# A change to a kernel

A Trainium2 kernel in Tile for eight cores. Each change is traced through the code before it is run; then its result is given, and at the end why.

## The inputs

From the reference program:

~~~python
D_MODEL = 1024
BATCH = 1
SEQ = 512
DEPTH = 1
D_MIX = D_MODEL
POOL_WIDTH = D_MIX // 4
POOL_WINDOWS = (2, 4, 8, 16)
POOL_GROUP = POOL_WIDTH // len(POOL_WINDOWS)
ATT_WIDTH = D_MIX - POOL_WIDTH
HEAD_DIM = 64
N_ATT_HEADS = ATT_WIDTH // HEAD_DIM
DILATED_GROUPS = ((128, 1), (512, 4), (2048, 16))
ATT_BLOCK = 128
N_BUCKETS = 32
MAX_DISTANCE = 2048
N_EXPERTS = 32
TOP_K = 4
D_FF = D_MODEL
SWIGLU_LIMIT = 7.0
SWIGLU_ALPHA = 1.702
MOE_BLOCK = 128
RMS_EPS = 1e-5
NEG_INF = -1e30
kernel_name = 'hybrid_pool_dilated_attn_moe'
_drawn_inputs = setup_float32
def setup_float32(seed: int = 0) -> dict:
    key = jax.random.key(0)
    ks = jax.random.split(key, 16)
    f32 = jnp.float32
    n_in = POOL_WIDTH + 3 * ATT_WIDTH
    nrm = lambda k, shape, scale: jax.random.normal(k, shape, f32) * scale
    return {
        'x': jax.random.normal(ks[0], (BATCH, SEQ, D_MODEL), f32),
        'norm1_g': 1.0 + nrm(ks[1], (DEPTH, D_MODEL), 0.05),
        'w_in': nrm(ks[2], (DEPTH, D_MODEL, n_in), D_MODEL ** -0.5),
        'pool_w': nrm(ks[3], (DEPTH, len(POOL_WINDOWS), POOL_GROUP, POOL_GROUP), POOL_GROUP ** -0.5),
        'pool_scale': 1.0 + nrm(ks[4], (DEPTH, POOL_WIDTH), 0.1),
        'rel_bias': nrm(ks[5], (N_BUCKETS, N_ATT_HEADS), 0.5),
        'w_out': nrm(ks[6], (DEPTH, D_MIX, D_MODEL), D_MIX ** -0.5),
        'norm2_g': 1.0 + nrm(ks[7], (DEPTH, D_MODEL), 0.05),
        'router_w': nrm(ks[8], (DEPTH, D_MODEL, N_EXPERTS), D_MODEL ** -0.5),
        'router_b': nrm(ks[9], (DEPTH, N_EXPERTS), 0.01),
        'w_gate_up': nrm(ks[10], (DEPTH, N_EXPERTS, D_MODEL, 2 * D_FF), D_MODEL ** -0.5),
        'b_gate_up': nrm(ks[11], (DEPTH, N_EXPERTS, 2 * D_FF), 0.02),
        'w_down': nrm(ks[12], (DEPTH, N_EXPERTS, D_FF, D_MODEL), D_FF ** -0.5),
        'b_down': nrm(ks[13], (DEPTH, N_EXPERTS, D_MODEL), 0.02),
        'final_g': 1.0 + nrm(ks[14], (D_MODEL,), 0.05),
    }
def setup_float32(seed=0):
    import zlib
    import numpy as np
    out = dict(_drawn_inputs(seed))
    spreads = {}
    factors = {'b_gate_up': 5.538, 'b_down': 6.299}
    for name, (base, spread) in spreads.items():
        noise = np.random.default_rng([zlib.crc32(name.encode()), seed]).standard_normal(out[name].shape)
        drawn = base * np.exp(spread * noise) if base else spread * noise
        out[name] = __import__('jax').numpy.asarray(drawn.astype(out[name].dtype))
    for name, factor in factors.items():
        out[name] = (out[name] * factor).astype(out[name].dtype)
    return out
def setup_inputs():
    return {k: jnp.asarray(v).astype(jnp.bfloat16) for k, v in setup_float32(0).items()}
~~~

## The kernel

This version passes the check below.

~~~python
import math
from contextlib import ExitStack
import ml_dtypes
import numpy as np
import concourse.bass as bass
import concourse.tile as tile
from concourse import mybir
from concourse.kernels.custom_comms.operand import get_peer_info
from concourse.libnrt import ArmIdentity
BF = mybir.dt.bfloat16
F32 = mybir.dt.float32
HF = mybir.dt.float16
ALU = mybir.AluOpType
ACT = mybir.ActivationFunctionType
AX = mybir.AxisListType
G8 = [list(range(8))]
CORES = ("core_a", "core_b", "hbm")
CAP = 96
EPS = 1e-5
NEG = -30000.0
WBUFS = 13
DEPTH = 4
N0, N1 = 18, 22
BUCKET_STARTS = [*range(16), 16, 22, 30, 40, 54, 73, 99, 134, 182, 246, 332, 450]
def input_shard_spec():
    return {
        "w_gate_up": (None, CORES, None, None),
        "b_gate_up": (None, CORES, None),
        "w_down": (None, CORES, None, None),
    }
def _bf(a):
    return np.asarray(a, np.float32).astype(ml_dtypes.bfloat16)
def _bias_rows():
    m = np.zeros((34, 640), np.float32)
    for j in range(639):
        delta = 511 - j
        if delta < 0:
            m[32, j] = NEG
            continue
        bucket = max(b for b, s in enumerate(BUCKET_STARTS) if s <= delta)
        m[bucket, j] = 1.0
        mult = (delta <= 128) + (delta % 4 == 0) + (delta % 16 == 0)
        if mult == 0:
            m[32, j] = NEG
        else:
            hi = float(_bf(math.log(mult)))
            m[32, j] = hi
            m[33, j] = math.log(mult) - hi
    return _bf(m)
def _pool_bands():
    out = np.zeros((8, 128, 3, 128), np.float32)
    for c in range(8):
        w = (2, 4, 8, 16)[c // 2]
        for s in range(128):
            for t in range(128):
                if 0 <= t - s < w:
                    out[c, s, 0, t] = 1.0 / min(t + 1, w)
                    out[c, s, 1, t] = 1.0 / w
                if t == s:
                    out[c, s, 0, t] -= 1.0
                    out[c, s, 1, t] -= 1.0
                if t + 128 - s < w:
                    out[c, s, 2, t] = 1.0 / w
    return _bf(out)
def _const_bf():
    eye = np.eye(128, dtype=np.float32)
    tri = np.zeros((128, 128), np.float32)
    one = np.zeros((128, 128), np.float32)
    for k in range(64):
        one[k, :] = 1.0
        for m in range(128):
            tri[k, m] = 1.0 if k < m % 64 else 0.0
    iota = np.broadcast_to(np.arange(1, CAP + 1, dtype=np.float32)[None], (128, CAP))
    return _bf(np.concatenate([eye, eye[::-1], tri, one, iota], axis=1))
def kernel(tc, ins, outs):
    with ExitStack() as es:
        _Kernel(tc, ins, outs, es).run()
class _Kernel:
    def __init__(self, tc, ins, outs, es):
        self.tc, self.nc, self.ins, self.out = tc, tc.nc, ins, outs[0]
        self.pool = es.enter_context(tc.sbuf_pool(name="main", bufs=1))
        self.wp = es.enter_context(tc.sbuf_pool(name="wts", bufs=1))
        self.psp = es.enter_context(tc.psum_pool(name="ps", bufs=1))
        self.drp = es.enter_context(tc.tile_pool(name="dr", bufs=1, space=bass.MemoryType.DRAM))
    def T(self, shape, dt, name, **kw):
        return self.pool.tile(shape, dt, name=name, **kw)
    def PS(self, dt=F32, last=False):
        return self.psp.tile([128, 512 if dt == F32 else 1024], dt, tag="pl" if last else "ps", bufs=1 if last else 7, name="ps")
    def run(self):
        with self.tc.manual_schedule(engines={mybir.EngineType.PE, mybir.EngineType.SP, mybir.EngineType.Pool}):
            self.body()
    def exchange(self, dst, src, **pattern):
        tc = self.tc
        with tc.collective(replica_groups=G8, shared_outs=[dst], sems=1) as cc:
            (s0,) = cc.sems
            inc = cc.remote_dma_broadcast_einops(dst, src, remote_sem=s0, **pattern)
            cc.wait_inc(s0, inc, acquire=[dst])
    def stream(self):
        ins = self.ins
        for i in range(16):
            e, j = divmod(i, 4)
            t = self.gu[e, j] = self.wp.tile([128, 8, 2, 256], BF, tag="w", bufs=WBUFS, name="gu")
            src = ins["w_gate_up"][0, e].rearrange("(k p) c -> p k c", p=128)
            for g in range(2):
                for kh in range(2):
                    yield self.wdma(t[:, 4 * kh:4 * kh + 4, g, :], src[:, 4 * kh:4 * kh + 4, g * 1024 + 256 * j:g * 1024 + 256 * j + 256])
        for i in range(8):
            q, e2 = divmod(i, 2)
            t = self.wp.tile([128, 2, 8, 256], BF, tag="w", bufs=WBUFS, name="wd")
            for ee in range(2):
                e = 2 * e2 + ee
                self.wd[q, e] = t[:, ee]
                src = ins["w_down"][0, e].rearrange("(f p) c -> p f c", p=128)
                for fh in range(2):
                    yield self.wdma(t[:, ee, 4 * fh:4 * fh + 4, :], src[:, 4 * fh:4 * fh + 4, q * 256:(q + 1) * 256])
    def weights(self, upto, after=None):
        while len(self.wq) < upto and next(self.wgen, None) is not None:
            if after is not None:
                self.dep(self.wq[-1], after.ins, "turn")
                after = None
    def dep(self, later, earlier, reason):
        self.tc.add_manual_dep(later, earlier.name, mybir.DependencyInfo(mybir.DependencyClass.Sync, mybir.DependencyReason.DATA), reason=reason)
    def wdma(self, dst, src):
        d = self.nc.sync.dma_start(out=dst, in_=src)
        if len(self.wq) >= DEPTH:
            self.dep(d.ins, self.wq[-DEPTH], "pace")
        self.wq.append(d.ins)
        return d
    def body(self):
        tc, nc, ins, out = self.tc, self.nc, self.ins, self.out
        T, PS = self.T, self.PS
        PE, DVE, SC, POOL, SP = nc.tensor, nc.vector, nc.scalar, nc.gpsimd, nc.sync
        self.gu, self.wd, self.wq, self.wgen = {}, {}, [], self.stream()
        SLOW = dict(allow_slow_non_contiguous=True)
        cbf_d = nc.inline_tensor(_const_bf(), name="cbf")
        oh_d = nc.inline_tensor(_bias_rows(), name="onehot")
        band_d = nc.inline_tensor(_pool_bands(), name="bands")
        def ids(eng):
            pid = eng.partition_id()
            grp = eng.snap(pid // 2)
            odd = eng.snap(pid % 2)
            return pid, grp, odd, eng.snap(grp * 3 + odd * 2), eng.snap(grp * 3 + 1)
        wz = T([128, 512], BF, "wz")
        DVE.memset(wz[:], 0.0)
        mhalf = T([128, 1], F32, "mhalf")
        POOL.memset(mhalf[:], -0.5)
        onesf = T([128, 128], F32, "onesf")
        POOL.memset(onesf[:], 1.0)
        lw = T([34, 2], BF, "lw")
        DVE.memset(lw[:], 1.0)
        cbf = T([128, 128 * 4 + CAP], BF, "cbf_s")
        SC.dma_start(out=cbf[:], in_=cbf_d[:, :])
        rowsb = T([8, 128], BF, "rowsb")
        SC.dma_start(out=rowsb[0:8, :], in_=ins["norm1_g"][0].rearrange("(k p) -> k p", p=128))
        xall = T([128, 4, 1024], BF, "xall", tag="s2")
        for i in range(4):
            SP.dma_start(out=xall[:, i, :], in_=ins["x"][0, i * 128:(i + 1) * 128, :])
        ident, flip, tri, ones = (cbf[:, 128 * n:128 * n + 128] for n in range(4))
        iota = cbf[:, 512:512 + CAP]
        wraw = T([128, 8, 416], BF, "wraw", tag="s4")
        win = ins["w_in"][0].rearrange("(k p) c -> p k c", p=128)
        pid, grp, odd, hA, hB = ids(SP)
        for o, src, n in ((0, hA * 64 + 256, 64), (64, hB * 64 + 256, 64), (128, hA * 64 + 1024, 64), (192, hB * 64 + 1024, 64),
                          (256, hA * 64 + 1792, 64)):
            SP.dma_start(out=wraw[:, :, o:o + n], in_=win[:, :, bass.ds(src, n)])
        ppid, pgrp, podd, pA, pB = ids(POOL)
        POOL.dma_start(out=lw[0:32, 0:1], in_=ins["rel_bias"][:, bass.ds(pA, 1)], **SLOW)
        POOL.dma_start(out=lw[0:32, 1:2], in_=ins["rel_bias"][:, bass.ds(pB, 1)], **SLOW)
        oh = T([34, 640], BF, "oh")
        POOL.dma_start(out=oh[:], in_=oh_d[:, :])
        identh = T([128, 128], HF, "identh")
        DVE.tensor_copy(identh[:], ident)
        identf = T([128, 128], F32, "identf")
        DVE.tensor_copy(identf[:], ident)
        pfill = PS(last=True)
        def fill(n, cols=512, bank=pfill):
            for _ in range(n):
                PE.matmul(bank[:, :cols], wz[:, 0:128], wz[:, :cols], start=True, stop=True)
        fill(6)
        g1c = T([128, 8], F32, "g1c")
        prow = PS(BF)
        pxT = [PS(BF) for _ in range(4)]
        ss = T([128, 4], F32, "ss")
        ms = T([128, 4], F32, "ms")
        rs = T([128, 4], F32, "rs1")
        diag = T([128, 4, 128], F32, "diag", tag="sgd")
        bline = self.drp.tile([2, 640], HF, name="bline")
        line = T([2, 640], HF, "line")
        for i in range(4):
            for k in range(8):
                PE.transpose(pxT[k // 2][:, (k % 2) * 512 + i * 128:(k % 2) * 512 + i * 128 + 128], xall[:, i, k * 128:(k + 1) * 128], ident)
            if i == 0:
                PE.transpose(prow[:, 0:8], rowsb[0:8, :], ident[0:8, 0:8])
                DVE.tensor_copy(g1c[:], prow[:, 0:8])
            junk = T([128, 1024], BF, "junk", bufs=2)
            if i == 2:
                DVE.scalar_tensor_tensor(junk[:], xall[:, i, :], 1.0, xall[:, i, :], op0=ALU.mult, op1=ALU.mult, accum_out=ss[:, i:i + 1])
            else:
                SC.activation(junk[:], xall[:, i, :], ACT.Square, accum_out=ss[:, i:i + 1])
            POOL.tensor_scalar(ms[:, i:i + 1], ss[:, i:i + 1], 1.0 / 1024.0, EPS, op0=ALU.mult, op1=ALU.add)
            POOL.tensor_tensor(rs[:, i:i + 1], ms[:, i:i + 1], mhalf[:], op=ALU.pow)
            POOL.tensor_scalar(diag[:, i, :], identf[:], rs[:, i:i + 1], None, op0=ALU.mult)
        for c0, n in ((0, 512), (512, 128)):
            ps = PS()
            PE.matmul(ps[0:2, :n], lw[:], oh[:, c0:c0 + n], start=True, stop=True)
            DVE.tensor_copy(line[:, c0:c0 + n], ps[0:2, :n])
        SP.dma_start(out=bline[:], in_=line[:])
        for o, src, n in ((320, hB * 64 + odd * 32 + 1792, 32), (352, grp * 64, 64)):
            SP.dma_start(out=wraw[:, :, o:o + n], in_=win[:, :, bass.ds(src, n)])
        self.weights(2)
        tab = T([128, 2, 512], HF, "tab")
        SP.dma_start(out=tab[:], in_=bass.AP(tensor=bline[:].tensor, offset=0, ap=[[1, 128], [640, 2], [1, 512]]))
        hT = T([128, 8, 512], HF, "hT", tag="s1")
        for k in range(8):
            pv = pxT[k // 2][:, (k % 2) * 512:(k % 2) * 512 + 512]
            if k % 2:
                SC.activation(hT[:, k, :], pv, ACT.Copy, scale=g1c[:, k:k + 1])
            else:
                DVE.tensor_scalar(hT[:, k, :], pv, g1c[:, k:k + 1], None, op0=ALU.mult)
        rows2 = T([72, 128], BF, "rows2")
        band = T([128, 3, 128], BF, "band")
        POOL.dma_start(out=band[:], in_=band_d[bass.ds(ppid, 1)].rearrange("a p b t -> p (a b) t"))
        plw = T([64, 32], BF, "plw")
        POOL.dma_start(out=plw[:], in_=ins["pool_w"][0][bass.ds(pgrp, 1), :, bass.ds(podd * 32, 32)].rearrange("a p d -> p (a d)"), **SLOW)
        pscb = T([128, 1], BF, "pscb")
        DVE.memset(pscb[:], 1.0)
        POOL.dma_start(out=pscb[96:128, :], in_=ins["pool_scale"][0, bass.ds(ppid * 32, 32)].rearrange("(p a) -> p a", a=1), **SLOW)
        psc = T([128, 1], F32, "psc")
        wo = T([128, 8, 1024], BF, "wo", tag="s3")
        wod = ins["w_out"][0]
        wo2 = wod[256:1024, :].rearrange("(p h c) n -> h c p n", p=4, h=3, c=64)
        wos = wo[:].rearrange("q (p o) n -> q p o n", o=2)
        SP.dma_start(out=wos[0:64, :, 0, :], in_=wo2[0])
        SP.dma_start(out=wos[0:64, :, 1, :], in_=wo2[2])
        SP.dma_start(out=wos[64:96, :, 0, :], in_=wo2[1, 0:32])
        SP.dma_start(out=wos[64:96, :, 1, :], in_=wo2[1, 32:64])
        SP.dma_start(out=wo[96:128, :, :], in_=wod[0:256, :].rearrange("(r c) n -> c r n", c=32))
        self.weights(N0)
        xo = T([128, 512], BF, "xo")
        g2b = T([128, 512], BF, "g2b")
        gfb = T([128, 512], BF, "gfb")
        for h in range(2):
            hs = slice(64 * h, 64 * h + 64)
            cs = slice(512 * h, 512 * h + 512)
            POOL.dma_start(out=xo[hs, :], in_=ins["x"][0, bass.ds(ppid * 64, 64), cs])
            POOL.dma_start(out=g2b[hs, :], in_=ins["norm2_g"][0, cs].partition_broadcast(64))
        rw = T([128, 8, 32], BF, "rw")
        POOL.dma_start(out=rows2[64:72, :], in_=ins["norm2_g"][0].rearrange("(k p) -> k p", p=128))
        POOL.dma_start(out=rows2[0:64, :], in_=ins["b_gate_up"][0].rearrange("e (f p) -> (e f) p", p=128))
        POOL.dma_start(out=rw[:], in_=ins["router_w"][0].rearrange("(k p) e -> p k e", p=128))
        rb = T([128, 32], BF, "rb")
        POOL.dma_start(out=rb[:], in_=ins["router_b"][0].partition_broadcast(128))
        bdn = T([32, 1024], BF, "bdn")
        POOL.dma_start(out=bdn[:], in_=ins["b_down"][0])
        for h in range(2):
            POOL.dma_start(out=gfb[64 * h:64 * h + 64, :], in_=ins["final_g"][512 * h:512 * h + 512].partition_broadcast(64))
        POOL.tensor_copy(psc[:], pscb[:])
        rec = T([128, 8, 64], HF, "rec")
        every = T([128, 8, 512], BF, "every", tag="s2")
        gall = T([128, 8, 4], BF, "gall")
        rall = T([128, 8, 1], F32, "rall")
        block = ExitStack()
        cc = block.enter_context(tc.collective(replica_groups=G8, shared_outs=[rec[:], every[:], gall[:], rall[:]], sems=4))
        qs = T([128, 512], BF, "qs")
        ks = T([128, 512], BF, "ks")
        psq, psk, prs = PS(), PS(), PS()
        fill(2)
        for k in range(8):
            PE.matmul(psq[:], wraw[:, k, 0:128], hT[:, k, :], start=k == 0, stop=k == 7)
            if k % 2:
                i = k // 2
                PE.matmul(prs[:, i * 128:(i + 1) * 128], onesf[:], diag[:, i, :], start=True, stop=True)
        rsb = T([128, 512], F32, "rsb", tag="hn", bufs=2)
        SC.copy(rsb[:], prs[:])
        for k in range(8):
            PE.matmul(psk[:], wraw[:, k, 128:256], hT[:, k, :], start=k == 0, stop=k == 7)
        DVE.scalar_tensor_tensor(qs[:], psq[:], 0.125, rsb[:], op0=ALU.mult, op1=ALU.mult)
        DVE.tensor_tensor(ks[:], psk[:], rsb[:], op=ALU.mult)
        mix = PS()
        items = [(i, h) for i in (3, 2, 1, 0) for h in range(2)]
        vu = T([128, 4, 160], HF, "vu")
        st = {}
        def scores(n):
            i, h = items[n]
            w = 128 * (i + 1)
            rows = slice(64 * h, 64 * h + 64)
            ps = PS()
            PE.matmul(ps[:, :w], qs[rows, i * 128:(i + 1) * 128], ks[rows, 0:w], start=True, stop=False)
            PE.matmul(ps[:, :w], flip, tab[:, h, 384 - 128 * i:512], start=False, stop=True)
            nm = T([128, 1], F32, "nm", bufs=4)
            DVE.tensor_reduce(nm[:], ps[:, :w], AX.X, ALU.max, negate=True)
            pr = T([128, 512], HF, "pr", bufs=4)
            ll = T([128, 1], F32, "ll", bufs=4)
            SC.activation(pr[:, :w], ps[:, :w], ACT.Exp, bias=nm[:], accum_out=ll[:])
            rl = T([128, 1], F32, "rl", bufs=4)
            DVE.reciprocal(rl[:], ll[:])
            DVE.tensor_scalar(pr[:, :w], pr[:, :w], rl[:], None, op0=ALU.mult)
            st[n] = pr
        def transposes(n):
            i, h = items[n]
            w = 128 * (i + 1)
            pr = st[n]
            pt = PS(HF)
            for j in range(i + 1):
                PE.transpose(pt[:, j * 128:(j + 1) * 128], pr[:, j * 128:(j + 1) * 128], identh[:])
            pts = T([128, 512], HF, "pts", bufs=3)
            (DVE.tensor_copy if h else SC.copy)(pts[:, :w], pt[:, :w])
            st[n] = pts
        def values(n):
            i, h = items[n]
            dv = slice(0, 64) if h == 0 else slice(64, 96)
            for j in range(i + 1):
                PE.matmul(mix[dv, i * 128:(i + 1) * 128], vu[:, j, dv], st[n][:, j * 128:(j + 1) * 128], start=j == 0, stop=j == i)
        mine = T([128, 8, 64], HF, "mine")
        mixv = mix[:].rearrange("p (s t) -> p s t", s=8)
        def evac(i):
            DVE.tensor_scalar(mine[:, 2 * i:2 * i + 2, :], mixv[:, 2 * i:2 * i + 2, :], psc[:], None, op0=ALU.mult)
        def vproj(ih):
            ps = PS()
            for ii in range(2):
                i = 2 * ih + ii
                for k in range(8):
                    PE.matmul(ps[:, ii * 160:ii * 160 + 160], hT[:, k, i * 128:(i + 1) * 128], wraw[:, k, 256:416], start=k == 0, stop=k == 7)
            DVE.tensor_tensor(vu[:, 2 * ih:2 * ih + 2, :], ps[:, 0:320].rearrange("p (a b) -> p a b", a=2),
                              rs[:, 2 * ih:2 * ih + 2].unsqueeze(2).to_broadcast([128, 2, 160]), op=ALU.mult)
        vproj(0)
        for n in range(2):
            scores(n)
        vproj(1)
        for n in range(2, 4):
            scores(n)
        psb = PS()
        for i in range(4):
            PE.matmul(psb[0:64, i * 128:(i + 1) * 128], vu[:, i, 96:160], band[:, 0 if i == 0 else 1, :], start=True, stop=i == 0)
            if i:
                PE.matmul(psb[0:64, i * 128:(i + 1) * 128], vu[:, i - 1, 96:160], band[:, 2, :], start=False, stop=True)
        pooled = T([64, 512], HF, "pooled")
        SC.copy(pooled[:], psb[0:64, :])
        for n in range(8):
            transposes(n)
            fill(2, 256)
            if n + 4 < 8:
                scores(n + 4)
            if n == 1:
                PE.matmul(mix[96:128, :], plw[:], pooled[:], start=True, stop=True, tile_position=(0, 96))
            if n:
                values(n - 1)
            if n in (2, 4, 6):
                evac(4 - n // 2)
        values(7)
        evac(0)
        fill(4)
        send0 = cc.remote_dma_broadcast_einops(rec[:], mine[:], remote_sem=cc.sems[0], rearrange="R P S F -> S P R F")
        cc.wait_inc(cc.sems[0], send0, acquire=[rec[:]])
        self.weights(N1, cc.last_trigger)
        pair = T([128, 2, 64], F32, "pair")
        POOL.tensor_tensor(pair[:, 0, :], identf[:, 0:64], identf[:, 64:128], op=ALU.add)
        POOL.tensor_scalar(pair[:, 0, :], pair[:, 0, :], 1.0 / 1024.0, None, op0=ALU.mult)
        POOL.tensor_copy(pair[:, 1, :], pair[:, 0, :])
        pairv = pair[:].rearrange("p a b -> p (a b)")
        prow = PS(BF)
        PE.transpose(prow[:, 0:72], rows2[:], ident[0:72, 0:72])
        cols = T([128, 72], F32, "cols")
        SC.copy(cols[:], prow[:, 0:72])
        upb = T([128, 4, 8], F32, "upb")
        POOL.tensor_scalar(upb[:], cols[:, 0:64].rearrange("p (e g f) -> p e g f", g=2, f=8)[:, :, 1, :], 1.0, None, op0=ALU.add)
        rwg = T([128, 8, 32], F32, "rwg")
        POOL.tensor_tensor(rwg[:], rw[:], cols[:, 64:72].unsqueeze(2).to_broadcast([128, 8, 32]), op=ALU.mult)
        px = [PS(), PS()]
        for c in range(2):
            for r in range(8):
                for h in range(2):
                    PE.matmul(px[c][64 * h:64 * h + 64, 0:256], rec[:, r, :], wo[:, r, 512 * h + 256 * c:512 * h + 256 * c + 256], start=r == 0, stop=False)
            PE.matmul(px[c][:, 0:256], ident, xo[:, 256 * c:256 * c + 256], start=False, stop=True)
        x2 = T([128, 512], F32, "x2")
        junk2 = T([128, 512], BF, "junk2")
        def rstd_of(cols_, name):
            pp = PS()
            for n_, c_ in enumerate(cols_):
                PE.matmul(pp[:, 0:1], pairv, c_, start=n_ == 0, stop=n_ == len(cols_) - 1)
            s2 = T([128, 1], F32, name + "m")
            DVE.tensor_scalar(s2[:], pp[:, 0:1], EPS, None, op0=ALU.add)
            r_ = T([128, 1], F32, name + "r")
            POOL.tensor_tensor(r_[:], s2[:], mhalf[:], op=ALU.pow)
            return r_
        s1 = T([128, 2], F32, "n2s")
        SC.activation(junk2[:, 0:256], px[0][:, 0:256], ACT.Square, accum_out=s1[:, 0:1])
        DVE.tensor_copy(x2[:, 0:256], px[0][:, 0:256])
        SC.activation(junk2[:, 256:512], px[1][:, 0:256], ACT.Square, accum_out=s1[:, 1:2])
        DVE.tensor_copy(x2[:, 256:512], px[1][:, 0:256])
        pxt = PS()
        for c in range(2):
            PE.transpose(pxt[:, c * 128:(c + 1) * 128], x2[:, c * 128:(c + 1) * 128], identf[:])
        rstd2 = rstd_of([s1[:, 0:1], s1[:, 1:2]], "n2")
        h2 = T([128, 512], BF, "h2")
        DVE.scalar_tensor_tensor(h2[:], x2[:], rstd2[:], g2b[:], op0=ALU.mult, op1=ALU.mult)
        send1 = cc.remote_dma_broadcast_einops(every[:], h2[:], remote_sem=cc.sems[1], repeat="R p f -> S p R f")
        for c in range(2, 4):
            PE.transpose(pxt[:, c * 128:(c + 1) * 128], x2[:, c * 128:(c + 1) * 128], identf[:])
        x2t = T([128, 512], F32, "x2t", tag="hn", bufs=2)
        SC.copy(x2t[:], pxt[:])
        plg = PS()
        for kk in range(8):
            h, c = kk // 4, kk % 4
            for dup in range(2):
                PE.matmul(plg[64 * dup:64 * dup + 64, 0:32], x2t[:, c * 128 + 64 * h:c * 128 + 64 * h + 64], rwg[:, kk, :], start=kk == 0, stop=kk == 7)
        lg = T([128, 32], F32, "lg")
        DVE.scalar_tensor_tensor(lg[:], plg[:, 0:32], rstd2[:], rb[:], op0=ALU.mult, op1=ALU.add)
        v8 = T([128, 8], F32, "v8")
        DVE.max(v8[:], lg[:])
        nv = T([128, 1], F32, "nv")
        DVE.tensor_scalar(nv[:], v8[:, 0:1], -1.0, None, op0=ALU.mult)
        ex = T([128, 32], F32, "ex")
        SC.activation(ex[:], lg[:], ACT.Exp, bias=nv[:])
        em = T([128, 32], F32, "em")
        es_ = T([128, 1], F32, "es_")
        DVE.scalar_tensor_tensor(em[:], lg[:], v8[:, 3:4], ex[:], op0=ALU.is_ge, op1=ALU.mult, accum_out=es_[:])
        er = T([128, 1], F32, "er")
        DVE.reciprocal(er[:], es_[:])
        gates = T([128, 8, 4], BF, "gates")
        DVE.tensor_scalar(gates[:], em[:].rearrange("p (s e) -> p s e", s=8), er[:], None, op0=ALU.mult)
        send2 = cc.remote_dma_broadcast_einops(gall[:], gates[:], remote_sem=cc.sems[2], rearrange="R P S F -> S P R F")
        cc.wait_inc(cc.sems[1], send1, acquire=[every[:]])
        cc.wait_inc(cc.sems[2], send2, acquire=[gall[:]])
        gates_sent = cc.last_trigger
        x2b = T([128, 512], F32, "x2b", tag="junk", bufs=2)
        fill(5)
        pgt = PS(BF)
        PE.transpose(pgt[0:32, 0:128], gates[:].rearrange("p s e -> p (s e)"), ident)
        gtt = T([32, 128], BF, "gtt")
        SC.copy(gtt[:], pgt[0:32, 0:128])
        pbd = PS()
        for h in range(2):
            PE.matmul(pbd[64 * h:64 * h + 64, :], gtt[:, 0:64], bdn[:, 512 * h:512 * h + 512], start=True, stop=True)
        DVE.tensor_tensor(x2b[:], pbd[:], x2[:], op=ALU.add)
        fill(3)
        msk = T([128, 8, 4], BF, "msk")
        DVE.tensor_scalar(msk[:], gall[:], 0.0, None, op0=ALU.is_gt)
        ppos = PS()
        PE.matmul(ppos[:, 0:32], tri[0:64, :], msk[0:64].rearrange("p r e -> p (r e)"), start=True, stop=False)
        for r in range(7):
            PE.matmul(ppos[:, 4 * (r + 1):32], ones[0:64, :], msk[0:64, r:r + 1, :].to_broadcast([64, 7 - r, 4]), start=False, stop=r == 6)
        fill(3)
        posm = T([128, 8, 4], BF, "posm")
        self.weights(4 * WBUFS, gates_sent)
        DVE.scalar_tensor_tensor(posm[:].rearrange("p r e -> p (r e)"), ppos[:, 0:32], 1.0, msk[:].rearrange("p r e -> p (r e)"), op0=ALU.add, op1=ALU.mult)
        def onehot(pos):
            P = T([128, 8, 4, CAP], BF, "P", tag="s4")
            for r, n in ((0, 1), (1, 1), (2, 2), (4, 2), (6, 2)):
                DVE.tensor_tensor(P[:, r:r + n].rearrange("p r e s -> p (r e) s"), iota.unsqueeze(1).to_broadcast([128, 4 * n, CAP]),
                                  pos[:, r:r + n, :].rearrange("p r e -> p (r e)").unsqueeze(2).to_broadcast([128, 4 * n, CAP]), op=ALU.is_equal)
            return P
        def gather(P):
            XT = T([128, 8, 4 * CAP], BF, "XT", tag="s1")
            for cc2 in range(2):
                pg = {(c, h): PS(last=cc2 == 1 and c + h == 4) for c in (2 * cc2, 2 * cc2 + 1) for h in range(2)}
                for r in range(8):
                    for c in (2 * cc2, 2 * cc2 + 1):
                        for h in range(2):
                            hs = slice(64 * h, 64 * h + 64)
                            PE.matmul(pg[c, h][:, 0:4 * CAP], every[hs, r, c * 128:(c + 1) * 128], P[hs, r].rearrange("p e s -> p (e s)"), start=r == 0, stop=r == 7)
                for lo, hi in ((0, CAP), (CAP, 4 * CAP)) if cc2 else ((0, 4 * CAP),):
                    for c, h in pg:
                        (SC.copy if h else DVE.tensor_copy)(XT[:, 4 * h + c, lo:hi], pg[c, h][:, lo:hi])
            return XT
        P = onehot(posm)
        XT = gather(P)
        posr = T([128, 8, 4], F32, "posr")
        DVE.scalar_tensor_tensor(posr[:].rearrange("p r e -> p (r e)"), ppos[:, 0:32], 1.0, msk[:].rearrange("p r e -> p (r e)"), op0=ALU.add, op1=ALU.mult)
        rounds = T([128, 1], F32, "rounds")
        top = T([128, 1], F32, "top")
        roundi = T([128, 1], mybir.dt.int32, "roundi")
        def count_rounds():
            pc = PS()
            PE.matmul(pc[:, 0:32], ones[0:64, :], msk[0:64].rearrange("p r e -> p (r e)"), start=True, stop=True)
            cnt = T([128, 4], F32, "cnt")
            DVE.tensor_reduce(cnt[:], pc[:, 0:32].rearrange("p (r e) -> p e r", r=8), AX.X, ALU.add)
            DVE.tensor_reduce(top[:], cnt[:], AX.X, ALU.max)
            DVE.tensor_scalar(rounds[:], top[:], float(CAP), None, op0=ALU.is_gt)
            for n in range(2, -(-512 // CAP)):
                DVE.scalar_tensor_tensor(rounds[:], top[:], float(n * CAP), rounds[:], op0=ALU.is_gt, op1=ALU.add)
            send3 = cc.remote_dma_broadcast_einops(rall[:], rounds[:], remote_sem=cc.sems[3], repeat="R p f -> S p R f")
            cc.wait_inc(cc.sems[3], send3, acquire=[rall[:]])
            block.close()
            DVE.tensor_reduce(top[:], rall[:].rearrange("p r f -> p (r f)"), AX.X, ALU.max)
            DVE.tensor_copy(roundi[:], top[:])
        def transposed(pv, gv, to, psl, col):
            pts = [PS(BF), PS(BF)]
            for r in range(8):
                hs = slice(64 * (r % 2), 64 * (r % 2) + 64)
                PE.transpose(pts[r % 2][0:CAP, (r // 2) * 64:(r // 2) * 64 + 64], pv(hs, r), ident[hs, hs])
            for r in range(8):
                hs = slice(64 * (r % 2), 64 * (r % 2) + 64)
                PE.matmul(psl[r % 2][0:CAP, col:col + 1], pv(hs, r), gv(hs, r), start=r < 2, stop=r >= 6)
            tv = to.rearrange("p (a b t) -> p b a t", b=2, t=64)
            for b in range(2):
                (SC.copy if b else DVE.tensor_copy)(tv[:, b], pts[b][0:CAP, 0:256].rearrange("p (a t) -> p a t", a=4))
        def slot_gates(to, psl, n):
            DVE.tensor_copy(to, psl[0][0:CAP, 0:n])
            DVE.tensor_tensor(to, to, psl[1][0:CAP, 0:n], op=ALU.add)
        def onehots(ee):
            if ee == 0:
                psl.extend((PS(last=True), PS()))
            transposed(lambda hs, r: P[hs, r, ee, :], lambda hs, r: gall[hs, r, ee:ee + 1], gat[0:CAP, ee, :], psl, ee)
            if ee == 3:
                slot_gates(gsl[0:CAP, :], psl, 4)
        gat = T([128, 4, 512], BF, "gat", tag="s5")
        gsl = T([128, 4], F32, "gsl")
        def gate_up(xt, gu, gbias, ubias, gs, us):
            for g in range(2):
                pgu = PS()
                for ff in range(2):
                    for k in range(8):
                        PE.matmul(pgu[:, ff * CAP:(ff + 1) * CAP], gu[:, k, g, ff * 128:(ff + 1) * 128], xt(k), start=k == 0, stop=k == 7)
                pv = pgu[:, 0:2 * CAP].rearrange("p (f s) -> p f s", f=2)
                if g == 0:
                    DVE.tensor_tensor(gs, pv, gbias.unsqueeze(2).to_broadcast([128, 2, CAP]), op=ALU.add)
                else:
                    for ff in range(2):
                        SC.activation(us[:, ff, :], pv[:, ff, :], ACT.Identity, bias=ubias[:, ff:ff + 1])
        def swiglu(gs, us, name):
            DVE.tensor_scalar(gs[:], gs[:], 7.0, None, op0=ALU.min)
            sg = T([128, 8, CAP], BF, "sg", tag="sgd")
            SC.activation(sg[:], gs[:], ACT.Sigmoid, scale=1.702)
            DVE.tensor_tensor(sg[:], sg[:], gs[:], op=ALU.mult)
            DVE.tensor_scalar(us[:], us[:], 8.0, -6.0, op0=ALU.min, op1=ALU.max)
            a = T([128, 8, CAP], BF, name)
            DVE.tensor_tensor(a[:], us[:], sg[:], op=ALU.mult)
            return a
        def preact():
            return T([128, 8, CAP], BF, "gs", bufs=2), T([128, 8, CAP], BF, "us", bufs=2)
        act = []
        psl = []
        def after(e, j):
            if e == 1:
                onehots(j)
            if e == 2 and j == 0:
                count_rounds()
            self.weights(4 * WBUFS + 16 * e + 4 * (j + 1))
        for e in range(4):
            gs, us = preact()
            for j in range(4):
                fs = slice(2 * j, 2 * j + 2)
                gate_up(lambda k: XT[:, k, e * CAP:(e + 1) * CAP], self.gu[e, j], cols[:, e * 16 + 2 * j:e * 16 + 2 * j + 2], upb[:, e, fs], gs[:, fs, :], us[:, fs, :])
                after(e, j)
            act.append(swiglu(gs, us, f"act{e}"))
        self.weights(96)
        x3 = T([128, 512], F32, "x3", tag="hn", bufs=2)
        s3 = T([128, 2], F32, "n3s")
        xg = T([128, 512], F32, "xg", tag="hn", bufs=2)
        px3 = None
        rs = T([128, 8, 8, 2, 64], BF, "rs", tag="s3")
        snd = [rs[:, q] for q in range(4)]
        rcv = [rs[:, 4 + q] for q in range(4)]
        sums = {}
        def presum(q, src):
            sums[q] = T([128, 2, 64], BF, "sm", bufs=2)
            half = T([128, 4, 128], F32, "half", tag="junk", bufs=2)
            rv = src.rearrange("p r k t -> p r (k t)")
            POOL.tensor_tensor(half[:], rv[:, 0:4, :], rv[:, 4:8, :], op=ALU.add)
            POOL.tensor_tensor(half[:, 0:2, :], half[:, 0:2, :], half[:, 2:4, :], op=ALU.add)
            POOL.tensor_tensor(sums[q][:].rearrange("p k t -> p (k t)"), half[:, 0, :], half[:, 1, :], op=ALU.add)
        def reduce(q):
            h, a = divmod(q, 2)
            hs = slice(64 * h, 64 * h + 64)
            cs = slice(256 * a, 256 * a + 256)
            if q < 3:
                sm = sums[q]
                for kk in range(2):
                    PE.matmul(px3[hs, 256 * a + 128 * kk:256 * a + 128 * kk + 128], sm[:, kk, :], ident, start=True, stop=True)
            else:
                for kk in range(2):
                    for r in range(8):
                        PE.matmul(px3[hs, 256 * a + 128 * kk:256 * a + 128 * kk + 128], rcv[q][:, r, kk, :], ident, start=r == 0, stop=r == 7)
            DVE.tensor_tensor(x3[hs, cs], px3[hs, cs], x2b[hs, cs], op=ALU.add)
            POOL.tensor_tensor(xg[hs, cs], x3[hs, cs], gfb[hs, cs], op=ALU.mult)
            SC.activation(junk2[hs, cs], x3[hs, cs], ACT.Square, accum_out=s3[hs, a:a + 1])
        def down(a, wt, gate, on_dve):
            py = PS()
            for f in range(8):
                PE.matmul(py[0:CAP, 0:256], a[:, f, :], wt[:, f, :], start=f == 0, stop=f == 7)
            yg = T([128, 256], BF, "yg", bufs=3)
            if on_dve:
                DVE.tensor_scalar(yg[0:CAP, :], py[0:CAP, 0:256], gate, None, op0=ALU.mult)
            else:
                SC.activation(yg[0:CAP, :], py[0:CAP, 0:256], ACT.Copy, scale=gate)
            return yg
        def combine(e, yg, po):
            for kk in range(2):
                PE.matmul(po[kk][:], yg[0:CAP, kk * 128:(kk + 1) * 128], gat[0:CAP, e, :], start=e == 0, stop=e == 3)
        def tokens(bank):
            return bank[:].rearrange("p (s t) -> p s t", s=8)
        def finish(q, e, yg, po):
            combine(e, yg, po)
            if e == 3:
                DVE.tensor_copy(snd[q][:, :, 0, :], tokens(po[0]))
                SC.copy(snd[q][:, :, 1, :], tokens(po[1]))
                self.exchange(rcv[q], snd[q], rearrange="R P S a b -> S P R a b")
        pend = None
        for q in range(4):
            po = [PS(), PS()]
            for e in range(4):
                yg = down(act[e], self.wd[q, e], gsl[0:CAP, e:e + 1], e % 2)
                if pend:
                    finish(*pend)
                pend = (q, e, yg, po)
                if q and e == 3:
                    presum(q - 1, rcv[q - 1])
                if q == 2 and e == 1:
                    px3 = PS(last=True)
                if q >= 2 and e == 1:
                    reduce(q - 2)
        finish(*pend)
        spare = PS()
        fill(2, bank=spare)
        reduce(2)
        n = nc.values_load(roundi[0:1, 0:1], min_val=0, max_val=-(-512 // CAP) - 1, skip_runtime_bounds_check_because="a count of thresholds passed")
        with tc.If(n > 0):
            for q in range(4):
                POOL.memset(snd[q], 0.0)
            with tc.For_i(0, n):
                DVE.tensor_scalar(posr[:], posr[:], -float(CAP), None, op0=ALU.add)
                with tc.For_i(0, 4) as e:
                    pe = T([128, 8], F32, "pe")
                    DVE.tensor_copy(pe[:].unsqueeze(2), posr[:, :, bass.ds(e, 1)])
                    ge = T([128, 8], BF, "ge")
                    DVE.tensor_copy(ge[:].unsqueeze(2), gall[:, :, bass.ds(e, 1)])
                    gb = T([128, 8], F32, "gb")
                    DVE.tensor_copy(gb[:], cols[:, bass.ds(e * 16, 8)])
                    ub = T([128, 8], F32, "ub")
                    DVE.tensor_copy(ub[:].unsqueeze(1), upb[:, bass.ds(e, 1), :])
                    Pe = T([128, 8, CAP], BF, "Pe", tag="s4")
                    DVE.tensor_tensor(Pe[:], iota.unsqueeze(1).to_broadcast([128, 8, CAP]), pe[:].unsqueeze(2).to_broadcast([128, 8, CAP]), op=ALU.is_equal)
                    Xe = T([128, 8, CAP], BF, "Xe", tag="s1")
                    with tc.For_i(0, 4) as c:
                        ec = T([128, 8, 128], BF, "ec", tag="sgd")
                        DVE.tensor_copy(ec[:], every[:, :, bass.ds(c * 128, 128)])
                        pg = [PS(), PS()]
                        for r in range(8):
                            for h in range(2):
                                hs = slice(64 * h, 64 * h + 64)
                                PE.matmul(pg[h][:, 0:CAP], ec[hs, r, :], Pe[hs, r, :], start=r == 0, stop=r == 7)
                        for h in range(2):
                            (SC.copy if h else DVE.tensor_copy)(Xe[:, bass.ds(c + 4 * h, 1), :], pg[h][:, 0:CAP].unsqueeze(1))
                    pslx = [PS(), PS()]
                    gate = T([128, 512], BF, "gatx", tag="s5")
                    gslx = T([128, 1], F32, "gslx")
                    transposed(lambda hs, r: Pe[hs, r, :], lambda hs, r: ge[hs, r:r + 1], gate[0:CAP, :], pslx, 0)
                    slot_gates(gslx[0:CAP, :], pslx, 1)
                    gs, us = preact()
                    with tc.For_i(0, 4) as j:
                        t = self.wp.tile([128, 8, 2, 256], BF, tag="w", bufs=WBUFS, name="gu")
                        for g in range(2):
                            SP.dma_start(out=t[:, :, g, :], in_=ins["w_gate_up"][0, bass.ds(e, 1), :, bass.ds(j * 256 + g * 1024, 256)].rearrange("a (k p) c -> p (a k) c", p=128))
                        fs = bass.ds(j * 2, 2)
                        gate_up(lambda k: Xe[:, k, :], t, gb[:, fs], ub[:, fs], gs[:, fs, :], us[:, fs, :])
                    ax = swiglu(gs, us, "act0")
                    with tc.For_i(0, 4) as q:
                        t = self.wp.tile([128, 2, 8, 256], BF, tag="w", bufs=WBUFS, name="wd")
                        SP.dma_start(out=t[:, 0], in_=ins["w_down"][0, bass.ds(e, 1), :, bass.ds(q * 256, 256)].rearrange("a (f p) c -> p (a f) c", p=128))
                        yg = down(ax, t[:, 0], gslx[0:CAP, :], True)
                        po = [PS(), PS()]
                        for kk in range(2):
                            PE.matmul(po[kk][:], yg[0:CAP, kk * 128:(kk + 1) * 128], gate[0:CAP, :], start=True, stop=True)
                            sv = rs[:, bass.ds(q, 1), :, kk, :].rearrange("p a s t -> p (a s) t")
                            DVE.tensor_tensor(sv, sv, tokens(po[kk]), op=ALU.add)
            for q in range(4):
                h, a = divmod(q, 2)
                hs, cs = slice(64 * h, 64 * h + 64), slice(256 * a, 256 * a + 256)
                self.exchange(rcv[0], snd[q], rearrange="R P S a b -> S P R a b")
                presum(q, rcv[0])
                px = PS()
                for kk in range(2):
                    PE.matmul(px[hs, 128 * kk:128 * kk + 128], sums[q][:, kk, :], ident, start=True, stop=True)
                to = x3 if q < 3 else x2b
                DVE.tensor_tensor(to[hs, cs], to[hs, cs], px[hs, 0:256], op=ALU.add)
                if q < 3:
                    POOL.tensor_tensor(xg[hs, cs], x3[hs, cs], gfb[hs, cs], op=ALU.mult)
                    SC.activation(junk2[hs, cs], x3[hs, cs], ACT.Square, accum_out=s3[hs, a:a + 1])
        fill(3, bank=PS())
        reduce(3)
        rstd3 = rstd_of([s3[:, 0:1], s3[:, 1:2]], "n3")
        y = T([128, 512], BF, "y")
        DVE.tensor_scalar(y[:, 0:256], xg[:, 0:256], rstd3[:], None, op0=ALU.mult)
        SC.activation(y[:, 256:512], xg[:, 256:512], ACT.Copy, scale=rstd3[:])
        fin = T([128, 8, 512], BF, "fin", tag="s2")
        oview = out[0].rearrange("(r t) (h c) -> h t r c", r=8, h=2)
        pa_of = {a.logical: a.pa for a in (ArmIdentity(k, n=128) for k in range(128))}
        with tc.collective(replica_groups=G8, shared_outs=[fin[:]], sems=3) as cc:
            for arm in tc.SwitchCoreId([mybir.EngineType.Pool, mybir.EngineType.SP, mybir.EngineType.Activation], n=128):
                rank = arm.logical % 8
                base = arm.logical - rank
                if rank:
                    peer = get_peer_info(arm.pa, pa_of[base])
                    cc.remote_dma(fin[:, rank, :], y[:], remote_sem=cc.sems[(rank - 1) // 3], pid=peer.peer_pid, routing_id=peer.peer_routing_id, dma_engine_mask=peer.peer_dma_mask)
                else:
                    cc.wait_entry_barrier(synchronizes=[fin[:]])
                    for h in range(2):
                        hs = slice(64 * h, 64 * h + 64)
                        (SP if h else SC).dma_start(out=oview[h, :, 0:1], in_=y[hs, :].unsqueeze(1))
                    for n in range(3):
                        ranks = range(3 * n + 1, min(3 * n + 4, 8))
                        total = sum(bin(get_peer_info(pa_of[base + r], arm.pa).peer_dma_mask).count("1") for r in ranks)
                        sl = slice(ranks[0], ranks[-1] + 1)
                        cc.wait_inc(cc.sems[n], total, acquire=[fin[:, sl, :]])
                        for h in range(2):
                            hs = slice(64 * h, 64 * h + 64)
                            (SP if h else SC).dma_start(out=oview[h, :, sl], in_=fin[hs, sl, :])
~~~

## The check

Each version is built for the chip and then run in the instruction-level simulator with its race detector on. The run must end, and the outputs must be finite and agree with the reference within bounds. A version can fail by a data race, a semaphore race, a deadlock, NaN or inf, wrong values, a read of memory that it has not written, or a refusal by the build. The simulator fills memory that was never written with NaN and refuses most reads of bytes that still belong to an earlier tile. Tile gives a tile its slot at its first write; tiles of one tag take their slots in the order in which the code first writes them, while other ready work may be reordered; a deadlock over slots is found when the kernel is built.

## Change 1, to the kernel above

~~~diff
--- before.py
+++ after.py
@@ -531,11 +531,14 @@
             return T([128, 8, CAP], BF, "gs", bufs=2), T([128, 8, CAP], BF, "us", bufs=2)
         act = []
         psl = []
+        more = []
         def after(e, j):
             if e == 1:
                 onehots(j)
             if e == 2 and j == 0:
                 count_rounds()
+            if e == 3 and j == 1:
+                more.append(nc.values_load(roundi[0:1, 0:1], min_val=0, max_val=-(-512 // CAP) - 1, skip_runtime_bounds_check_because="a count of thresholds passed"))
             self.weights(4 * WBUFS + 16 * e + 4 * (j + 1))
         for e in range(4):
             gs, us = preact()
@@ -614,21 +617,20 @@
         spare = PS()
         fill(2, bank=spare)
         reduce(2)
-        n = nc.values_load(roundi[0:1, 0:1], min_val=0, max_val=-(-512 // CAP) - 1, skip_runtime_bounds_check_because="a count of thresholds passed")
-        with tc.If(n > 0):
+        with tc.If(more[0] > 0):
             for q in range(4):
                 POOL.memset(snd[q], 0.0)
-            with tc.For_i(0, n):
+            with tc.For_i(0, more[0]):
                 DVE.tensor_scalar(posr[:], posr[:], -float(CAP), None, op0=ALU.add)
                 with tc.For_i(0, 4) as e:
                     pe = T([128, 8], F32, "pe")
                     DVE.tensor_copy(pe[:].unsqueeze(2), posr[:, :, bass.ds(e, 1)])
                     ge = T([128, 8], BF, "ge")
                     DVE.tensor_copy(ge[:].unsqueeze(2), gall[:, :, bass.ds(e, 1)])
-                    gb = T([128, 8], F32, "gb")
-                    DVE.tensor_copy(gb[:], cols[:, bass.ds(e * 16, 8)])
-                    ub = T([128, 8], F32, "ub")
-                    DVE.tensor_copy(ub[:].unsqueeze(1), upb[:, bass.ds(e, 1), :])
+                    gub = T([128, 2, 8], F32, "gub")
+                    DVE.tensor_copy(gub[:, 0, :], cols[:, bass.ds(e * 16, 8)])
+                    DVE.tensor_copy(gub[:, 1:2, :], upb[:, bass.ds(e, 1), :])
+                    gub = gub[:].rearrange("p g f -> p (g f)")
                     Pe = T([128, 8, CAP], BF, "Pe", tag="s4")
                     DVE.tensor_tensor(Pe[:], iota.unsqueeze(1).to_broadcast([128, 8, CAP]), pe[:].unsqueeze(2).to_broadcast([128, 8, CAP]), op=ALU.is_equal)
                     Xe = T([128, 8, CAP], BF, "Xe", tag="s1")
@@ -643,18 +645,22 @@
                         for h in range(2):
                             (SC.copy if h else DVE.tensor_copy)(Xe[:, bass.ds(c + 4 * h, 1), :], pg[h][:, 0:CAP].unsqueeze(1))
                     pslx = [PS(), PS()]
-                    gate = T([128, 512], BF, "gatx", tag="s5")
+                    ovx = T([128, 512 + 16 * CAP], BF, "ovx", tag="s5")
+                    gate = ovx[:, 0:512]
                     gslx = T([128, 1], F32, "gslx")
                     transposed(lambda hs, r: Pe[hs, r, :], lambda hs, r: ge[hs, r:r + 1], gate[0:CAP, :], pslx, 0)
                     slot_gates(gslx[0:CAP, :], pslx, 1)
-                    gs, us = preact()
-                    with tc.For_i(0, 4) as j:
-                        t = self.wp.tile([128, 8, 2, 256], BF, tag="w", bufs=WBUFS, name="gu")
-                        for g in range(2):
-                            SP.dma_start(out=t[:, :, g, :], in_=ins["w_gate_up"][0, bass.ds(e, 1), :, bass.ds(j * 256 + g * 1024, 256)].rearrange("a (k p) c -> p (a k) c", p=128))
-                        fs = bass.ds(j * 2, 2)
-                        gate_up(lambda k: Xe[:, k, :], t, gb[:, fs], ub[:, fs], gs[:, fs, :], us[:, fs, :])
-                    ax = swiglu(gs, us, "act0")
+                    gux = ovx[:, 512:512 + 16 * CAP].rearrange("p (f s) -> p f s", s=CAP)
+                    with tc.For_i(0, 8) as j:
+                        t = self.wp.tile([128, 2, 8, 256], BF, tag="w", bufs=WBUFS, name="gux")
+                        SP.dma_start(out=t[:, 0], in_=ins["w_gate_up"][0, bass.ds(e, 1), :, bass.ds(j * 256, 256)].rearrange("a (k p) c -> p (a k) c", p=128))
+                        pgu = PS()
+                        for ff in range(2):
+                            for k in range(8):
+                                PE.matmul(pgu[:, ff * CAP:(ff + 1) * CAP], t[:, 0, k, ff * 128:(ff + 1) * 128], Xe[:, k, :], start=k == 0, stop=k == 7)
+                        DVE.tensor_tensor(gux[:, bass.ds(j * 2, 2), :], pgu[:, 0:2 * CAP].rearrange("p (f s) -> p f s", f=2),
+                                          gub[:, bass.ds(j * 2, 2)].unsqueeze(2).to_broadcast([128, 2, CAP]), op=ALU.add)
+                    ax = swiglu(gux[:, 0:8, :], gux[:, 8:16, :], "act0")
                     with tc.For_i(0, 4) as q:
                         t = self.wp.tile([128, 2, 8, 256], BF, tag="w", bufs=WBUFS, name="wd")
                         SP.dma_start(out=t[:, 0], in_=ins["w_down"][0, bass.ds(e, 1), :, bass.ds(q * 256, 256)].rearrange("a (f p) c -> p (a f) c", p=128))
~~~

### Trace

1. Hunks in order.
 - `more = []` and `after` gain a `values_load` of `roundi` at e=3, j=1.
 - The old load `n` before the `If` goes; `tc.If` and `tc.For_i(0, ...)` use `more[0]`.
 - `gb` and `ub` ([128,8] F32 each) become `gub` [128,2,8] F32, viewed as [128,16].
 - `gatx` [128,512] BF, tag s5, becomes `ovx` [128, 512+16*CAP], tag s5; `gate` and `gux` are views of it.
 - The overflow loop over j goes from 4 trips of `gate_up` to 8 trips of one column block, with `t` [128,2,8,256] in tag "w", one `pgu` bank from "ps", and a DVE add in place of the ACT Identity for the up half.
 - `swiglu` receives two APs instead of two tiles; `preact()` is no longer called there.

2. Moved load: who writes `roundi` first? Calls of `after` run (0,0)...(0,3),(1,0)...(3,3). At (2,0) `count_rounds()` traces `DVE.tensor_copy(roundi[:], top[:])`. At (3,1), five calls later, the load reads it. Only that line writes `roundi`, so the early value is the value the old place would have read. `more` is defined before `after` and is filled once, as the condition holds once. A remaining use of the deleted name `n`? Inside the `If` the only former use was `For_i(0, n)`, now changed; the final `for n in range(3)` binds its own.

3. Can the earlier load close a cycle of waits? It makes engines wait for `roundi`, which needs `rall`, hence `send3` of all eight cores. Each core's `send3` needs `rounds`, from `pc`, from `msk`, from `gall`. On PE, which runs in written order, the matmul into `pc` sits at e=2, j=0, ahead of the load at e=3, j=1. On Pool no compute line is written between (2,0) and (3,1). A peer's `send3` therefore never stands behind that peer's load, and no core waits for another's later work.

4. SP, also in written order: are weight DMAs held behind the load that PE needs before it? The stream yields 16*4 + 8*4 = 96 DMAs. Targets are 52+16e+4(j+1): (0,0) 56, (1,3) 84, (2,1) 92, (2,2) 96. All 96 are traced before (3,1), so none of them follows the load on SP. Those DMAs wait for "w" slots that earlier PE matmuls free: tile 23 reuses the slot of tile 10 (`gu[2,2]`), read at e=2, j=2, before PE's load. DVE and ACT evacuations at e=2 do not depend on `roundi` either. The move costs at most a stall.

5. Does the value survive to the `If`? `values_load` returns a value as the old `n` was, and `n` already fed both an `If` and a `For_i`. Between load and use lie four down quarters and three or four `exchange` calls. No printed line rewrites a register of the kernel's own there. How many registers the builder keeps free is not printed; one value is held.

6. `gub` shapes and indices. `gub[:, 0, :]` is [128,8] from `cols[:, ds(e*16, 8)]`: e=0 columns 0..7, e=3 columns 48..55, the gate half. `gub[:, 1:2, :]` is [128,1,8] and so is `upb[:, ds(e,1), :]`. The view "p (g f)" puts gate in 0..7 and up, with its +1, in 8..15. Rebinding the name leaves only an AP, but the AP still refers to the tile, as `self.wd[q, e] = t[:, ee]` holds one. Reads `gub[:, ds(j*2, 2)]`: j=0 gives 0..1, j=4 gives 8..9, j=7 gives 14..15. In bounds and all written, by DVE, before the DVE add. The Trainium skill's vector page warns that the DVE's pipeline drain does not make a same-engine read safe without a semaphore; Tile emits those from tracked accesses, and both go through the tile.

7. Space of `ovx`: 512 + 16*96 = 2048 elements, 4096 bytes per partition. `gat` is 4*512*2 = 4096 bytes. Tag s5 does not grow. `gub` is 64 bytes against 32+32. The "w" tile is 2*8*256*2 = 8192 bytes, equal to 8*2*256*2.

8. Does `ovx` take `gat`'s slot too early? Its first write is in `transposed`, inside the `If`. The last read of `gat` is `combine(3, ...)` in `finish(*pend)`, traced before the `If`. On the next trip of e, the previous `ovx` was last read in the q loop by `gate[0:CAP, :]`, and the loop's back edge is a full barrier. The slot hand-over closes.

9. Do the two views of `ovx` collide? `gate` covers columns 0..511, partitions 0..95; `gux` starts at 512. f = j*2..j*2+1 at 96 each: j=0 writes 512..703, j=7 writes f 14..15, columns 1856..2047, the last. All sixteen f are written on 128 partitions before `swiglu` reads. The unwritten `gate` partitions 96..127 are never read: `combine`'s loop counterpart reads `gate[0:CAP, :]`.

10. Weight columns by hand. Source `ds(j*256, 256)`: j=0 is 0..255 (gate f 0,1), j=3 is 768..1023 (gate f 6,7), j=4 is 1024..1279 (up f 0,1, stored in f 8,9), j=7 is 1792..2047. The old code used j*256+g*1024, the same columns. Destination `t[:, 0]` is [128,8,256], source "p (a k) c" is [128,8,256]. `t[:, 1]` is never written; is it read? The matmuls use `t[:, 0, k, ...]` only.

11. The j body. `pgu[:, 0:96]` and `[:, 96:192]` are two groups in one bank, opened one after the other: ff=0 completes k=0..7 before ff=1 starts. The Trainium skill's PSUM page says a first matmul clears the bits of the bank, not data; ff=0 adds nothing afterwards, so its sums stand. 192 fp32 columns fit 512. The DVE add has one PSUM tensor input and one SBUF, legal by that page, and writes BF into SBUF. `pgu` is read after both groups through tracked accesses.

12. "ps" slots: `pslx` takes two, `pts` two more, all drained by `slot_gates` and the copies; one `pgu` per trip follows, where two came before. Seven slots suffice, no tile outlives the trip.

13. `swiglu` on APs: `gs[:]` and `us[:]` are full slices of [128,8,96] APs. The in-place min/max have input and output identical, not partially overlapping, so the 2-port warning about shifted overlap does not apply. Gate reads f 0..7, up f 8..15: clip to 7, sigmoid, and up clipped to [-6, 8] after the +1 in `upb`. The up half now gets its bias from DVE rather than ACT, the same sum rounded to BF. `sg` in tag sgd follows `ec`, whose last matmul reads came in the c loop. `act0` reuses the slot of `act[0]`, last read by `down` before the `If`.

14. Weighing. No fault was found. The riskiest new access is the moved read of `roundi`, closed by `DVE.tensor_copy(roundi[:], top[:])` traced at (2,0) and by the 96 weight DMAs all being issued before it. What remains is the builder's treatment of a long-held register and of dynamic slices on views. The forecast is a pass.

Verdict before the run: it passes the check (chance of passing: 86 in 100).

### Result

The version passed the check.

## Why change 1 passed

A near version deadlocked:

~~~text
concourse.bass_interp.DeadlockException: Deadlock detected!
Tile gux_2003 (needed by I-2004, BassTileLoopBlock from kernel.py::653) is waiting for a slot of tag 's2' of pool 'main' (bufs=1); all of that tag's slots are held by every_292.
If the tiles on a line above must be live at the same time, raise bufs= for their tag or give some of them another tag.
Core 0, ins I-2036, InstTensorScalarPtr from kernel.py::522 deadlocked waiting for instruction I-2035, InstTensorTensor from kernel.py::660 to complete in instruction I-2036
[cut]
~~~

From that version to this one:

~~~diff
--- before.py
+++ after.py
@@ -646,9 +646,10 @@
                             (SC.copy if h else DVE.tensor_copy)(Xe[:, bass.ds(c + 4 * h, 1), :], pg[h][:, 0:CAP].unsqueeze(1))
                     pslx = [PS(), PS()]
-                    gate = T([128, 512], BF, "gatx", tag="s5")
+                    ovx = T([128, 512 + 16 * CAP], BF, "ovx", tag="s5")
+                    gate = ovx[:, 0:512]
                     gslx = T([128, 1], F32, "gslx")
                     transposed(lambda hs, r: Pe[hs, r, :], lambda hs, r: ge[hs, r:r + 1], gate[0:CAP, :], pslx, 0)
                     slot_gates(gslx[0:CAP, :], pslx, 1)
-                    gux = T([128, 16, CAP], BF, "gux", tag="s2")
+                    gux = ovx[:, 512:512 + 16 * CAP].rearrange("p (f s) -> p f s", s=CAP)
                     with tc.For_i(0, 8) as j:
                         t = self.wp.tile([128, 2, 8, 256], BF, tag="w", bufs=WBUFS, name="gux")
~~~

The easiest place to break is where the sixteen preactivation columns live. `ovx` takes tag `s5`, whose earlier tile `gat` is last read by `combine` in `finish(*pend)`, traced before `tc.If(more[0] > 0)`. Nothing inside the `If` reads `gat`, so its slot is free when `transposed` first writes `ovx`. `gux` is then only the view `ovx[:, 512:512 + 16 * CAP]` and asks for no slot of its own. 512 + 16*96 = 2048 bf16 elements is 4096 bytes, exactly `gat`'s size.

The near version wrote `gux = T([128, 16, CAP], BF, "gux", tag="s2")`. The one slot of `s2` belongs to `every`, which `DVE.tensor_copy(ec[:], every[:, :, bass.ds(c * 128, 128)])` reads again on each later trip of e and each later round. A tile written outside the loop and read in it cannot be released in the middle of the body, while `gux` needs the slot there. The message names the wait and the holder: "Tile gux_2003 ... is waiting for a slot of tag 's2'", "held by every_292". The waiting pair, `InstTensorScalarPtr` on `InstTensorTensor`, is likely the first line of `swiglu` behind the add into `gux`. The deciding rule, one slot per live tile of a tag with bufs=1, comes from the message and the code.

On a chip. No chip run of this version is shown, and a pass in the simulator leaves that open.

The trace in hindsight. The forecast was right. Step 8 decided it: `gat` dies in `finish(*pend)` before the `If`, so `s5` is free for `ovx`; steps 7 and 9 add the equal 4096 bytes and the disjoint columns 0..511 and 512..2047. Recounted against the code, the 96 weight DMAs, tile 23 on tile 10's slot and the j=7 range 1856..2047 all hold. Step 5 left the builder's register supply open and step 14 the dynamic slices on views; the pass settles both for the build. Whether the test's inputs enter the `If` is not printed, so the arithmetic inside it rests on the trace rather than on the run.

To carry over. When a loop body gets a new tile on a shared bufs=1 tag, check that the tag's current holder, if it was written outside the loop, has its last read before the loop, counting reads at the top of the next trip; then compare the two sizes.
